# A change to a kernel

A Trainium2 kernel in raw Bass. Each change is traced through the code before it is run; then its result is given, and at the end why.

## The inputs

From the reference program:

~~~python
D_MODEL = 1024
BATCH = 1
SEQ = 256
DEPTH = 2
N_MEM = 256
EPS = 1e-6
ROPE_THETA = 10000.0
ATT_HEADS = 8
ATT_KV_HEADS = 2
ATT_HEAD_DIM = D_MODEL // ATT_HEADS
IDX_HEADS = 4
IDX_DIM = 64
TOPK_MAX = 256
Q_BLOCK = 128
GDN_HEADS = 8
GDN_DK = 128
GDN_DV = 128
CONV_K = 4
CHUNK = 64
XATT_HEADS = 4
XATT_HEAD_DIM = D_MODEL // XATT_HEADS
FF_DIM = -(-8 * D_MODEL // (3 * 256)) * 256
A_Q = ATT_HEADS * ATT_HEAD_DIM
A_KV = ATT_KV_HEADS * ATT_HEAD_DIM
I_Q = IDX_HEADS * IDX_DIM
I_K = IDX_DIM
I_W = IDX_HEADS
B_QK = GDN_HEADS * GDN_DK
B_V = GDN_HEADS * GDN_DV
B_QKV = 2 * B_QK + B_V
B_A = GDN_HEADS
B_B = GDN_HEADS
G_A = A_Q
G_B = B_V
IN_SPLITS = (A_Q, A_KV, A_KV, I_Q, I_K, I_W, B_QKV, B_A, B_B, G_A, G_B)
IN_COLS = A_Q + 2 * A_KV + I_Q + I_K + I_W + B_QKV + B_A + B_B + G_A + G_B
kernel_name = "hybrid_dsa_gdn_parallel_block"
_drawn_inputs = setup_inputs
def setup_inputs(seed: int = 0) -> dict:
    key = jax.random.key(seed)
    ks = jax.random.split(key, 24)
    f32 = jnp.float32
    def dense(k, shape, fan_in):
        return jax.random.normal(k, shape, f32) * (fan_in ** -0.5)
    def gain(k):
        return 1.0 + 0.02 * jax.random.normal(k, (DEPTH, D_MODEL), f32)
    x = jax.random.normal(ks[0], (BATCH, SEQ, D_MODEL), f32)
    mem = jax.random.normal(ks[1], (BATCH, N_MEM, D_MODEL), f32)
    offsets = jax.random.randint(ks[2], (BATCH, 1), 0, 1024, dtype=jnp.int32)
    positions = offsets + jnp.arange(SEQ, dtype=jnp.int32)[None, :]
    dt = jnp.exp(jax.random.uniform(ks[6], (DEPTH, GDN_HEADS), f32,
                                    jnp.log(0.001), jnp.log(0.1)))
    return {
        "x": x,
        "mem": mem,
        "positions": positions,
        "norm_mix_pre": gain(ks[3]),
        "w_in": dense(ks[4], (DEPTH, D_MODEL, IN_COLS), D_MODEL),
        "conv_w": 0.5 * jax.random.normal(ks[5], (DEPTH, CONV_K, B_QKV), f32),
        "a_log": jnp.log(jax.random.uniform(ks[7], (DEPTH, GDN_HEADS), f32, 1.0, 16.0)),
        "dt_bias": dt + jnp.log(-jnp.expm1(-dt)),
        "gdn_norm": 1.0 + 0.02 * jax.random.normal(ks[8], (DEPTH, GDN_DV), f32),
        "w_out": dense(ks[9], (DEPTH, A_Q, D_MODEL), A_Q),
        "norm_mix_post": gain(ks[10]),
        "norm_x_pre": gain(ks[11]),
        "norm_mem": gain(ks[12]),
        "w_xq": dense(ks[13], (DEPTH, D_MODEL, D_MODEL), D_MODEL),
        "w_xkv": dense(ks[14], (DEPTH, D_MODEL, 2 * D_MODEL), D_MODEL),
        "w_xo": dense(ks[15], (DEPTH, D_MODEL, D_MODEL), D_MODEL),
        "norm_x_post": gain(ks[16]),
        "norm_ffn_pre": gain(ks[17]),
        "w_gu": dense(ks[18], (DEPTH, D_MODEL, 2 * FF_DIM), D_MODEL),
        "w_down": dense(ks[19], (DEPTH, FF_DIM, D_MODEL), FF_DIM),
        "norm_ffn_post": gain(ks[20]),
    }
def setup_inputs(seed=0):
    import zlib
    import numpy as np
    out = dict(_drawn_inputs(seed))
    spreads = {}
    factors = {'norm_x_pre': 3.009, 'norm_x_post': 2.948, 'norm_ffn_post': 3.622}
    for name, (base, spread) in spreads.items():
        noise = np.random.default_rng([zlib.crc32(name.encode()), seed]).standard_normal(out[name].shape)
        drawn = base * np.exp(spread * noise) if base else spread * noise
        out[name] = __import__('jax').numpy.asarray(drawn.astype(out[name].dtype))
    for name, factor in factors.items():
        out[name] = (out[name] * factor).astype(out[name].dtype)
    return out
~~~

## The kernel

This version passes the check below. Parts that the changes do not touch are left out, as marked.

~~~python
from contextlib import ExitStack
import numpy as np
import concourse.bass as bass
from concourse import mybir
ALU = mybir.AluOpType
ACT = mybir.ActivationFunctionType
AX_X = mybir.AxisListType.X
F32 = mybir.dt.float32
F32R = mybir.dt.float32r
BF16 = mybir.dt.bfloat16
I32 = mybir.dt.int32
P = 128
D = 1024
KT = D // P
S = 256
TILES = S // P
# ... lines 17 to 20 left out
IDX_HEADS, IDX_DIM = 4, 64
TOPK = min(256, S // 4)
CONV_K = 4
G_HEADS = 8
# ... lines 25 to 35 left out
STREAM = (
    [("xk", i) for i in range(3)] + [("iq", 0), ("small", 0), ("k", 0), ("v", 0)]
    + [("q", i) for i in range(4)]
    + [("bk", i) for i in range(4)] + [("bq", i) for i in range(4)] + [("bv", i) for i in range(4)]
    + [("ga", i) for i in range(4)] + [("gb", i) for i in range(4)]
    + [("xk", 3), ("xv", 0)] + [("out", i) for i in range(4)] + [("xv", i) for i in range(1, 4)]
# ... lines 42 to 45 left out
HALVES = 2 * len(STREAM)
RAWS, HIGHS = 5, 4
# ... lines 48 to 58 left out
C_AFTER, C_UPTO, C_IDXBIAS, C_LEVEL = (N_FIRST + n * P for n in range(4))
N_CONST = C_LEVEL + 64 * len(LEVELS)
R_CONV, R_MEM, R_GDN, R_DT, R_ALOG = 0, 96, 104, 105, 113
N_PARAM = 121
# ... lines 63 to 72 left out
        self.marks, self.banks = {}, {}
        self.held = {}
        self.after = {}
        self.layer = 0
class Steps:
    def __init__(self, plan, sem, name):
        self.plan, self.sem, self.name, self.count = plan, sem, name, 0
    def mark(self, what):
        self.count += 1
        self.plan.marks[self.name, self.plan.layer, what] = self.count
        return 1
    def at(self, layer, what):
        return self.sem, self.plan.marks.get((self.name, layer, what), 1)
def program(nc, plan, x_in, mem_in, pos_in, weights, params, pre_gains, post_gains, consts, consts_b, m_dram, t_dram, out):
    with ExitStack() as ctx:
        top = [SBUF_START]
        def sb(name, cols, dt=F32, at=None, skip=0):
# ... lines 90 to 97 left out
        def steps(name):
            return Steps(plan, ctx.enter_context(nc.semaphore(name)), name)
        def sem(name):
            return ctx.enter_context(nc.semaphore(name))
# ... lines 102 to 111 left out
        param_t = sb("param", N_PARAM)
# ... lines 113 to 116 left out
        gates_t = sb("gates", 2 * D * TILES)
        conv_t = sb("conv", 3 * D * TILES)
        th_t = sb("th", 1024)
        sq_t = sb("sq", 1024)
# ... lines 121 to 133 left out
        gain_t = sb("post_gain", D, F32, rc_t)
# ... lines 135 to 137 left out
        psum = ctx.enter_context(nc.psum_tensor("psum", [P, 8, 512], F32))
# ... lines 139 to 144 left out
        y_parts = feat(y_high_t), feat(y_low_t)
# ... lines 146 to 148 left out
        rope = rope_t[:, :].rearrange("p (w t) -> p w t", w=4)
        ident = const_t[:, C_IDENT:C_IDENT + P]
        after = const_t[:, C_AFTER:C_AFTER + P]
        upto = const_t[:, C_UPTO:C_UPTO + P]
        idx_bias = const_t[:, C_IDXBIAS:C_IDXBIAS + P]
# ... lines 154 to 158 left out
        gates = gates_t[:, :].rearrange("p (k t) -> p k t", t=S)
        conv = conv_t[:, :].rearrange("p (k t) -> p k t", t=S)
        th = th_t[:, :].rearrange("p (b n) -> p b n", b=2)
        sq = sq_t[:, :].rearrange("p (b n) -> p b n", b=2)
        grp = lambda t: t[:, 0:2048].rearrange("p (g h n) -> p g h n", g=4, h=4)
        decay, attn, m_up = grp(decay_t), grp(attn_t), grp(m_t)
        xn = ra_t[:, :].rearrange("p (c d) -> p c d", c=TILES)
        idx_relu = ra_t[:, 0:1024].rearrange("p (h s) -> p h s", h=IDX_HEADS)
        idx_val = ra_t[:, 1024:1536].rearrange("p (c s) -> p c s", c=TILES)
        iq = rb_t[:, 0:512].rearrange("p (b t) -> p b t", b=2)
        ik = rb_t[:, 512:768]
# ... lines 170 to 178 left out
        g_after = vx_t[:, :].rearrange("p (c h n) -> p c h n", c=TILES, h=G_HEADS)
# ... lines 180 to 189 left out
        o_tok = grp(m_t)
# ... lines 191 to 201 left out
        ss, rs = tiny(2), tiny(2)
        ss2, rs2 = tiny(2), tiny(2)
# ... lines 204 to 210 stand in the diff
        ss_kq = tiny(32).rearrange("p (c b) -> p c b", c=TILES)
        rk, v_scale, d_k, m_scale, o_eps, k_scale0 = two(), two(), two(), two(), two(), tiny(8)
        half_gdn = tiny(1)
        spare = tiny(1)
        mx, nmx, psumr, pinv = (tiny(16).rearrange("p (c h) -> p c h", c=TILES) for _ in range(4))
# ... lines 216 to 226 left out
        slots = steps("slots")
        mem_high_ready, mem_low_ready = sem("mem_high_ready"), sem("mem_low_ready")
        dve_part, act_part = steps("dve_part"), steps("act_part")
# ... lines 230 to 232 left out
        pe_gdn = steps("pe_gdn")
# ... lines 234 to 236 left out
        act_copy = steps("act_copy")
        act_gate = steps("act_gate")
        act_conv = steps("act_conv")
        act_att = steps("act_att")
        act_gdn = steps("act_gdn")
        act_ff = steps("act_ff")
        dve_norm = steps("dve_norm")
        dve_rope = steps("dve_rope")
        dve_gate = steps("dve_gate")
        dve_idx = steps("dve_idx")
        dve_conv = steps("dve_conv")
        dve_att = steps("dve_att")
        dve_gdn = steps("dve_gdn")
        dve_ff = steps("dve_ff")
        pool_norm = steps("pool_norm")
# ... lines 252 to 258 stand in the diff
        def bank(what):
            return psum[:, plan.banks.get((plan.layer, what), 0), :]
# ... lines 261 to 266 left out
        def y_tile(c):
            return psum[:, 4 + 2 * c:6 + 2 * c, :].rearrange("p b n -> p (b n)")
        def cols(ap, n):
            m = ap.shape[-1]
            return ap.unsqueeze(2).broadcast_to([P, m, n])
        def heads(ap, m):
            return ap.unsqueeze(1).broadcast_to([P, m, ap.shape[-1]])
        def even(t, s):
            return t.rearrange("p h (b w c) -> p (h b) w c", w=2, c=s)[:, :, 0, :]
        def highs(act, done, upto):
            for n in range(done[0], min(upto, TOTAL)):
                act.wait_ge(raw_loaded[n % RAWS], 16 * (n // RAWS + 1))
                if n >= HIGHS:
                    act.wait_ge(slots.sem, n - HIGHS + 1)
                nc.scalar.activation(high[:, n % HIGHS, :], raw[:, n % RAWS, :], ACT.Copy).then_inc(high_ready, 1)
                done[0] = n + 1
        def lows(eng, done, upto, mine):
            for n in range(done[0], min(upto, TOTAL)):
                k = n % RAWS
                if mine(n):
                    eng.wait_ge(high_ready, n + 1)
# ... lines 288 to 304 stand in the diff
            sp.dma_start(mem_block(kx_t)[:, 0, :], mem_in[0:P]).then_inc(mem_loaded[0], 16)
            sp.dma_start(const_t[:, 0:N_FIRST], consts[:, 0:N_FIRST]).then_inc(consts_loaded, 16)
# ... lines 307 to 322 left out
        def _(pe):
            pe.wait_ge(consts_loaded, 16)
            for j in range(4):
                c, half = j // 2, j % 2
# ... lines 327 to 331 left out
            for layer in range(DEPTH):
# ... lines 333 to 336 left out
                def mark(done, what):
                    plan.after[layer, what] = used[0]
                    return done.mark(what)
                def claim(what, reader, banks=range(7)):
                    b = min(banks, key=lambda b: ((b - turn[0]) % 8))
                    turn[0] = (b + 1) % 8
                    if b in last:
                        pe.wait_ge(*last[b][0].at(layer, last[b][1]))
                    last[b] = reader
                    plan.banks[layer, what] = b
                    return psum[:, b, :]
# ... lines 348 to 380 left out
                def norm_transposes(which):
                    for c in range(TILES):
                        pe.wait_ge(*dve_norm.at(layer, ("xn", which, c)))
# ... lines 384 to 391 left out
                for i in range(2):
                    wide(("xk", i), mem_gain, (act_copy, ("xk", i)), range(4))
                norm_transposes("mix")
# ... lines 395 to 401 stand in the diff
                for c in range(TILES):
                    for k in range(KT):
                        mm = product(o[:, S + 20 * c:S + 20 * c + 20], pick(h, lambda t: t[:, k, c * P:(c + 1) * P]),
                                     pick(w, lambda t: t[:, k * P:k * P + 20]), k == 0, k == KT - 1)
                mm.then_inc(slots.sem, mark(slots, ("small", 0)))
# ... lines 407 to 417 left out
                wide(("q", 0), h, (dve_rope, ("q", 0)))
                pe.wait_ge(*dve_rope.at(layer, "iq"))
                pe.wait_ge(*dve_rope.at(layer, "ik"))
                for c in range(TILES):
# ... lines 422 to 428 stand in the diff
                                           ik[lo:lo + 64, 0:keys], start=True, stop=True)
                        mm.then_inc(pe_idx.sem, mark(pe_idx, what))
                for i in range(1, 4):
                    wide(("q", i), h, (dve_rope, ("q", i)))
                misc = psum[:, 7, :]
# ... lines 434 to 438 left out
                def gram(kind, g, other, banks):
# ... lines 440 to 442 left out
                    for i in range(4):
                        hd = 4 * hh + i
# ... lines 445 to 474 left out
                for c in range(TILES):
                    pe.wait_ge(*dve_idx.at(layer, ("bias", c)))
                    pe.wait_ge(*dve_rope.at(layer, ("q", 3)))
                    keys, n_h = (c + 1) * P, 4 // (c + 1)
                    for j in range(HEADS // n_h):
                        what = ("scores", c, j)
                        o = claim(what, (act_att, what))
                        for i in range(n_h):
                            hd = n_h * j + i
# ... lines 484 to 555 left out
                for s in LEVELS:
# ... lines 557 to 576 left out
                    for g in range(4):
# ... lines 578 to 582 left out
                        tr.then_inc(pe_gdn.sem, mark(pe_gdn, what))
                def solve(g):
                    what = ("solved", g)
                    o = claim(what, (dve_gdn, ("v_new", g)))
                    pe.wait_ge(*act_gdn.at(layer, ("t_up", LEVELS[-1], g)))
                    pe.wait_ge(*dve_gdn.at(layer, ("v_tok" if g < 2 else "rhs", g)))
                    for i in range(4):
                        mm = pe.matmul(o[:, i * P:(i + 1) * P], t_up[:, g, i, :], rhs[:, g, i, :], start=True, stop=True)
# ... lines 591 to 597 stand in the diff
                for g in range(2):
                    solve(g)
                for g in range(2):
# ... lines 601 to 606 left out
                    mm.then_inc(pe_gdn.sem, mark(pe_gdn, what))
                for g in range(2):
                    what = ("ks", g)
                    o = claim(what, (dve_gdn, what))
                    pe.wait_ge(*act_gdn.at(layer, ("state", g)))
                    for i in range(4):
                        hd = 4 * g + i
# ... lines 614 to 617 left out
                for g in range(2):
                    what = ("qs", g)
                    o = claim(what, (dve_gdn, what))
                    for i in range(4):
                        hd = 4 * g + i
                        mm = pe.matmul(o[:, i * P:(i + 1) * P], conv[:, 8 + hd, P:S], state[:, hd, :], start=True, stop=True)
                    mm.then_inc(pe_gdn.sem, mark(pe_gdn, what))
# ... lines 625 to 628 left out
                    read_out(g)
                pe.wait_ge(mem_high_ready, 4 * layer + 4)
# ... lines 631 to 637 stand in the diff
                    for i in range(2):
                        hd = 2 * j + i
                        for c in range(TILES):
                            tr = pe.transpose(o[:, i * S + c * P:i * S + (c + 1) * P], o_tok[:, 2 * c + hd // 4, hd % 4, :], ident)
                    tr.then_inc(pe_gdn.sem, mark(pe_gdn, what))
                def values(i):
                    if i % 2 == 0:
                        xv[i // 2] = [claim(("xv", c, i // 2), (act_copy, ("xv", c, i // 2)), (i + c,)) for c in range(TILES)]
# ... lines 646 to 659 stand in the diff
                norm_transposes("x")
                values(3)
                pe.wait_ge(*dve_part.at(layer, ("h_low", "x", 1, 1)))
                for i in range(4):
                    wide(("xq", i), h, (act_copy, ("xq", i)), range(4, 8))
                for c in range(TILES):
                    for j in range(2):
                        what = ("xs", c, j)
                        o = claim(what, (act_att, what), range(4))
                        pe.wait_ge(*act_copy.at(layer, ("xq", 2 * j + 1)))
                        for i in range(2):
                            hd = 2 * j + i
# ... lines 672 to 693 left out
                banks = y_banks("xo")
# ... lines 695 to 700 left out
                def down(i):
# ... lines 702 to 709 left out
                                mm.then_inc(pe_out.sem, mark(pe_out, "down"))
                        mm.then_inc(slots.sem, mark(slots, ("down", i) if k else (("down", i), "first")))
# ... lines 712 to 720 left out
        def _(act):
# ... lines 722 to 728 left out
            done = [0]
            highs(act, done, 1)
            for j in range(4):
                c, half = j // 2, j % 2
                act.wait_ge(mem_pe, j + 1)
                nc.scalar.activation(mem_feat[:, 4 * half:4 * half + 4, c * P:(c + 1) * P],
                                     psum[:, j, :].rearrange("p (k t) -> p k t", k=4), ACT.Copy).then_inc(mem_act, 1)
            def mem_highs(half):
                for k in range(4 * half, 4 * half + 4):
                    ins = nc.scalar.activation(mem_gain[0][:, k, :], mem_feat[:, k, :], ACT.Copy, scale=param_t[:, R_MEM + k:R_MEM + k + 1])
                ins.then_inc(mem_high_ready, 1)
# ... lines 740 to 743 left out
            highs(act, done, HIGHS)
            act.wait_ge(table, TABLE_STEPS)
            nc.scalar.activation(rope, angles, ACT.Sin).then_inc(tables_act, 1)
            act.wait_ge(mem_pool, 2 * TILES)
# ... lines 748 to 754 stand in the diff
                def load_pre_gain(row):
                    act.dma_start(pre_gain_t[:, :], pre_gains[layer * 3 + row:layer * 3 + row + 1, :].broadcast_to([P, D]))\
# ... lines 757 to 760 left out
                def h_highs(which):
                    for c in range(TILES):
                        for half in range(2):
# ... lines 764 to 766 left out
                            nc.scalar.activation(h[0][:, 4 * half:4 * half + 4, c * P:(c + 1) * P],
                                                 bank(what).rearrange("p (k t) -> p k t", k=4), ACT.Copy).then_inc(act_part.sem, act_part.mark(what))
# ... lines 769 to 805 left out
                def copy(out, src, producer, what, done, name, **kw):
                    high_parts(ahead(what, 3))
                    act.wait_ge(*producer.at(layer, what))
                    nc.scalar.activation(out, src, ACT.Copy, **kw).then_inc(done.sem, done.mark(name))
# ... lines 810 to 812 left out
                def keys_out(i):
                    copy(flat(kx[:, 2 * i:2 * i + 2, :]), bank(("xk", i)), slots, ("xk", i), act_copy, ("xk", i))
                keys_out(0)
                keys_out(1)
# ... lines 817 to 823 stand in the diff
                nc.scalar.activation(a_exp, param_t[:, R_ALOG:R_ALOG + 8], ACT.Exp).then_inc(act_gdn.sem, act_gdn.mark("a"))
                act.wait_ge(*dve_gate.at(layer, "abs"))
                nc.scalar.activation(ga_e, ga_abs, ACT.Exp, scale=-1.0).then_inc(act_gdn.sem, act_gdn.mark("e"))
                act.wait_ge(*dve_gate.at(layer, "w"))
                nc.scalar.activation(ga_ln, ga_w, ACT.Ln).then_inc(act_gdn.sem, act_gdn.mark("ln"))
                copy(flat(v_tok), bank(("v", 0)), slots, ("v", 0), act_copy, "v", scale=0.5)
                for c in range(TILES):
                    keys = (c + 1) * P
                    if c == 1:
                        act.wait_ge(*dve_idx.at(layer, ("score", 0)))
# ... lines 834 to 867 left out
                        .then_inc(act_conv.sem, act_conv.mark(("sq", j)))
# ... lines 869 to 877 left out
                for c in range(TILES):
                    keys, n_h = (c + 1) * P, 4 // (c + 1)
                    for j in range(HEADS // n_h):
                        high_parts(ahead(("scores", c, j), 3))
                        act.wait_ge(*dve_att.at(layer, ("max", c, j)))
                        for i in range(n_h):
                            hd = n_h * j + i
                            ins = nc.scalar.activation((p0, p1)[c][:, hd, :], bank(("scores", c, j))[:, i * keys:(i + 1) * keys], ACT.Exp,
# ... lines 886 to 903 left out
                def gate(part, i, block0):
# ... lines 905 to 924 left out
                for s in LEVELS:
                    for g in range(4):
                        copy(flat(t_up[:, g, :, :]), bank(("t_up", s, g)), pe_gdn, ("t_up", s, g), act_gdn, ("t_up", s, g))
                    if s in LEVELS:
                        mem_highs(s // 64)
                load_gain(0)
# ... lines 931 to 948 stand in the diff
                load_pre_gain(1)
# ... lines 950 to 953 left out
                for c in range(TILES):
                    for j in range(2):
                        high_parts(ahead(("xs", c, j), 3))
                        act.wait_ge(*dve_att.at(layer, ("xmax", c, j)))
                        for i in range(2):
                            hd = 2 * j + i
                            ins = nc.scalar.activation(px[:, c, hd, :], bank(("xs", c, j))[:, i * S:(i + 1) * S], ACT.Exp,
# ... lines 961 to 977 left out
                    nc.scalar.activation(th[:, i % 2, :], bank(("gate", i)), ACT.Tanh, scale=0.5).then_inc(act_ff.sem, act_ff.mark(("tanh", i)))
# ... lines 979 to 993 left out
        def _(pool):
            nc.gpsimd.memset(attn_t[:, :], 0.0).then_inc(zeros_ready, 1)
            pool.wait_ge(consts_loaded, 16)
            for c in range(TILES):
                pool.wait_ge(mem_act, c + 1)
                nc.gpsimd.tensor_tensor(rs[:, c:c + 1], ss[:, c:c + 1], eps_col, ALU.add).then_inc(mem_pool, 1)
# ... lines 1000 to 1007 stand in the diff
                    pool.wait_ge(*ready.at(layer, what))
                    nc.gpsimd.tensor_tensor(r, sums, more, ALU.add).then_inc(pool_norm.sem, pool_norm.mark(("mean", name)))
# ... lines 1010 to 1016 left out
                def postnorm(part, product):
# ... lines 1018 to 1022 left out
                                .then_inc(pool_norm.sem, pool_norm.mark(("half", part, c)))
                    for c in range(TILES):
                        low_parts(ahead(product, 2 if part == "mix" else 1))
                        if product != "down":
                            pool.wait_ge(*pool_norm.at(layer, ("half", part, c)))
# ... lines 1028 to 1034 left out
                for g in range(4):
                    c, hh = g // 2, g % 2
                    o = oscale[:, c, 4 * hh:4 * hh + 4]
# ... lines 1038 to 1055 stand in the diff
            dve.wait_ge(consts_loaded, 16)
            for c in range(TILES):
# ... lines 1058 to 1063 left out
            def then(ins):
                count[0] += 1
                ins.then_inc(table, 1)
# ... lines 1067 to 1076 left out
            def mem_lows(half, count):
                dve.wait_ge(mem_high_ready, count)
                for k in range(4 * half, 4 * half + 4):
                    ins = V.scalar_tensor_tensor(out=mem_gain[1][:, k, :], in0=mem_feat[:, k, :], scalar=param_t[:, R_MEM + k:R_MEM + k + 1],
                                                 in1=mem_gain[0][:, k, :].bitcast(F32), op0=ALU.mult, op1=ALU.subtract)
                ins.then_inc(mem_low_ready, 1)
            mem_lows(0, 1)
# ... lines 1084 to 1090 stand in the diff
            then(nc.vector.scalar_tensor_tensor(out=turns, in0=ang, scalar=-1.0, in1=ang, op0=ALU.mult, op1=ALU.max))
            then(nc.vector.tensor_scalar(angles[:, 0::2, :], turns.rearrange("p (n t) -> p n t", n=2), -1.0, PI / 2, ALU.mult, ALU.add))
# ... lines 1093 to 1098 left out
            for layer in range(DEPTH):
                plan.layer = layer
                def link(ins, done, name):
                    ins.then_inc(done.sem, done.mark(name))
                    dve.wait_ge(*done.at(layer, name))
                def prenorm(which, row):
                    dve.wait_ge(pre_loaded, 16 * (3 * layer + row + 1))
                    for c in range(TILES):
                        dve.wait_ge(*pool_norm.at(layer, ("pre", which, c)))
                        V.scalar_tensor_tensor(out=xn[:, c, :], in0=x[:, c, :], scalar=rs[:, c:c + 1], in1=pre_gain_t[:, :], op0=ALU.mult, op1=ALU.mult)\
                            .then_inc(dve_norm.sem, dve_norm.mark(("xn", which, c)))
                    for c in range(TILES):
                        for half in range(2):
                            what = ("h", which, c, half)
                            low_parts(ahead(what, 2))
                            dve.wait_ge(*act_part.at(layer, what))
                            to = slice(4 * half, 4 * half + 4), slice(c * P, (c + 1) * P)
                            V.tensor_tensor(h[1][:, to[0], to[1]], bank(what).rearrange("p (k t) -> p k t", k=4),
                                            h[0][:, to[0], to[1]].bitcast(F32), ALU.subtract).then_inc(dve_part.sem, dve_part.mark(("h_low", which, c, half)))
                def postnorm(part, product, row, final=False):
                    start = 0 if product == "down" else 512
                    if start:
                        low_parts(ahead((product, 1), 2))
# ... lines 1122 to 1139 stand in the diff
                        else:
                            ins.then_inc(dve_norm.sem, dve_norm.mark(("x", part, c)))
                            if part == "mix":
                                low_parts(ahead((product, LAST[product]), 3 + c))
                def rotate(what, key, out, blocks, cos, half, name, buf):
                    src = bank(key)[:, 0:blocks * S].rearrange("p (b t) -> p b t", b=blocks)
                    tmp = rope_tmp[:, buf, 0:blocks * S].rearrange("p (b t) -> p b t", b=blocks)
                    low_parts(ahead(key, 2))
                    dve.wait_ge(*slots.at(layer, key))
                    for lo in range(0, P, half):
                        o = lo ^ half
# ... lines 1151 to 1179 stand in the diff
                    rotate("q", ("q", i), q[:, 2 * i:2 * i + 2, :], 2, 0, 64, ("q", i), (i + 1) % 2)
                for c in range(TILES):
                    if c == 1:
                        low_parts(ahead(("logits", 0, 1), 5))
# ... lines 1184 to 1198 stand in the diff
                            rotate_q(2)
                            V.memset(spare, 0.0)
                        dve.drain()
                        V.max(top8, val)
# ... lines 1203 to 1242 left out
                for c in range(TILES):
                    keys, n_h = (c + 1) * P, 4 // (c + 1)
# ... lines 1245 to 1288 left out
                def eliminate(steps):
                    for k in steps:
# ... lines 1291 to 1295 left out
                        ins = V.tensor_tensor(rest, rest, tmp, ALU.subtract)
# ... lines 1297 to 1340 left out
                for g in range(2):
# ... lines 1342 to 1344 left out
                    V.tensor_tensor(rhs[:, 2 + g, :, :], rhs[:, 2 + g, :, :], pred, ALU.subtract).then_inc(dve_gdn.sem, dve_gdn.mark(("rhs", 2 + g)))
# ... lines 1346 to 1354 left out
                for g in range(4):
                    c, hh = g // 2, g % 2
                    s4 = slice(4 * hh, 4 * hh + 4)
# ... lines 1358 to 1365 stand in the diff
                    V.scalar_tensor_tensor(out=oscale[:, c, s4], in0=oss[:, c, s4], scalar=1.0 / DH, in1=o_eps[:, c, s4],
# ... lines 1367 to 1382 stand in the diff
                    low_parts(ahead(("xs", c, j), 2))
                    dve.wait_ge(*pe_x.at(layer, ("xs", c, j)))
                    row_max(bank(("xs", c, j)).rearrange("p (h s) -> p h s", h=2), c, 2 * j, 2, X_DH ** -0.5, ("xmax", c, j))
                def x_normalise(c, j):
                    dve.wait_ge(*act_att.at(layer, ("xs", c, j)))
# ... lines 1388 to 1391 left out
                for j in range(4):
                    low_parts(ahead(("ox", j), 2))
                    dve.wait_ge(*act_att.at(layer, ("ox", j)))
# ... lines 1395 to 1398 left out
                for i in range(FF_SLOTS):
                    low_parts(ahead(("gate", i), 2))
                    dve.wait_ge(*act_ff.at(layer, ("tanh", i)))
                    link(V.scalar_tensor_tensor(out=sq[:, i % 2, :], in0=th[:, i % 2, :], scalar=1.0, in1=bank(("gate", i)),
                                                op0=ALU.add, op1=ALU.mult), dve_ff, ("silu", i))
                    low_parts(ahead(("up", i), 2))
                    dve.wait_ge(*slots.at(layer, ("up", i)))
                    V.scalar_tensor_tensor(out=sq[:, i % 2, :], in0=sq[:, i % 2, :], scalar=0.5, in1=bank(("up", i)),
                                           op0=ALU.mult, op1=ALU.mult).then_inc(dve_ff.sem, dve_ff.mark(("ff", i)))
                    dve.wait_ge(*act_part.at(layer, ("ff", i)))
                    V.tensor_tensor(ff[1][:, i % 3, :, :].rearrange("p k t -> p (k t)"), sq[:, i % 2, :],
                                    ff[0][:, i % 3, :, :].rearrange("p k t -> p (k t)").bitcast(F32), ALU.subtract)\
                        .then_inc(dve_part.sem, dve_part.mark(("ff_low", i)))
# ... lines 1412 to 1418 stand in the diff
    return t[:, :].rearrange("p (c d) -> p c d", c=TILES)
def flat(ap):
    return ap.rearrange("p a b -> p (a b)")
# ... lines 1422 to 1442 left out
def lay_out(inputs):
    w = {k: np.asarray(v) for k, v in inputs.items()}
    stream = np.zeros((DEPTH, HALVES, P, HALF), np.float32)
    def blocks(m):
        return m.reshape(-1, P, m.shape[1]).transpose(1, 0, 2)
    for layer in range(DEPTH):
        w_in = w["w_in"][layer]
        part = lambda name: w_in[:, COL[name]:COL[name] + SIZES[name]]
# ... lines 1451 to 1472 left out
    for layer in range(DEPTH):
# ... lines 1474 to 1482 left out
    for layer in range(DEPTH):
# ... lines 1484 to 1495 left out
    plan = Plan()
    for _ in range(2):
# ... lines 1498 to 1505 left out
~~~

## The check

Each version is built for the chip and then run in the instruction-level simulator with its race detector on. The run must end, and the outputs must be finite and agree with the reference within bounds. A version can fail by a data race, a semaphore race, a deadlock, NaN or inf, wrong values, a read of memory that it has not written, or a refusal by the build. The simulator fills memory that was never written with NaN and refuses most reads of bytes that still belong to an earlier tile.

## Change 1, to the kernel above

~~~diff
--- before.py
+++ after.py
@@ -204,7 +204,9 @@
         ss2a, more = tiny(2), tiny(2)
         small = tiny(2 * 20).rearrange("p (c n) -> p c n", c=TILES)
         two = lambda: tiny(16).rearrange("p (c h) -> p c h", c=TILES)
-        ga_x, ga_abs, ga_e, ga_w, ga_ln, ga_t, ga_r, g_tok, beta = (two() for _ in range(9))
+        ga_abs, ga_w, ga_ln, ga_r, g_tok, beta = (two() for _ in range(6))
+        ga_x, ga_t, ga_e = (psum[:, 7, n:n + 16].rearrange("p (c h) -> p c h", c=TILES) for n in (64, 80, 96))
+        after_psum = psum[:, 7, P:2 * P]
         a_exp = tiny(8)
         top8 = tiny(8)
         e_last, e_cum = tiny(8), tiny(8)
@@ -252,7 +254,6 @@
         x_ready = sem("x_ready")
         table = sem("table")
         pool_gdn = steps("pool_gdn")
-        pool_part = steps("pool_part")
         pre_loaded = sem("pre_loaded")
         t_cleared, m_stored, m_gathered, t_scattered, t_loaded = (sem(n) for n in ("t_cleared", "m_stored", "m_gathered", "t_scattered", "t_loaded"))
         zeros_ready = sem("zeros_ready")
@@ -288,17 +289,20 @@
                     eng.tensor_tensor(low[:, k, :], raw[:, k, :], high[:, n % HIGHS, :].bitcast(F32), ALU.subtract).then_inc(low_ready[k], 1)
                 done[0] = n + 1
         def vector_low(n):
-            return n % 3 == 2
+            part, i = STREAM[n % HALVES // 2]
+            if n < 6:
+                return n % 3 == 2
+            if part in ("bk", "bq", "bv"):
+                return False
+            if part == "xk" and i < 3 or part == "xv" and i > 0 or (part, i) in (("xo", 3), ("gate", 0), ("up", 0)):
+                return True
+            return n % (2 if part in ("gate", "up", "down") else 4) == 1
         def pool_low(n):
             return not vector_low(n)
         def diagonal(dram, b):
             return bass.AP(dram.tensor, b * BLOCK * (MATS * P + 1), [[P, MATS], [MATS * P, BLOCK], [1, BLOCK]])
         def ahead(what, extra):
-            return plan.after.get((plan.layer, what), 0) + extra + HIGHS - 3
-        def y_low(eng, layer, done, j):
-            eng.wait_ge(*act_part.at(layer, ("y", j)))
-            eng.tensor_tensor(flat(y_parts[1][:, 2 * j:2 * j + 2, :]), flat(y[:, 2 * j:2 * j + 2, :]),
-                              flat(y_parts[0][:, 2 * j:2 * j + 2, :]).bitcast(F32), ALU.subtract).then_inc(done.sem, done.mark(("y_low", j)))
+            return plan.after.get((plan.layer, what), 0) + extra
         block = ctx.enter_context(nc.Block())
         @block.sync
         def _(sp):
@@ -395,7 +399,7 @@
                 wide(("xk", 2), mem_gain, (act_copy, ("xk", 2)), range(4))
                 pe.wait_ge(*dve_part.at(layer, ("h_low", "mix", 1, 1)))
                 wide(("iq", 0), h, (dve_rope, "iq"))
-                o = claim(("small", 0), (act_copy, "small"))
+                o = claim(("small", 0), (dve_gate, "x"))
                 n = HALF_AT["small", 0]
                 wide_half(o[:, 0:S], n, h).then_inc(slots.sem, mark(slots, "ik"))
                 w = weights_here(n + 1)
@@ -422,7 +426,7 @@
                     keys = (c + 1) * P
                     for odd in range(2):
                         what = ("logits", c, odd)
-                        o = claim(what, (act_att, what))
+                        o = claim(what, (dve_idx, ("score", c)) if odd else (act_att, what))
                         lo = 64 * odd
                         for b in range(2):
                             mm = pe.matmul(o[:, b * keys:(b + 1) * keys], iq[lo:lo + 64, b, c * P:(c + 1) * P],
@@ -591,7 +595,7 @@
                     mm.then_inc(pe_gdn.sem, mark(pe_gdn, what))
                 def read_out(g):
                     what = ("o", g)
-                    o = claim(what, (act_gdn, ("o", g)))
+                    o = claim(what, (dve_gdn if g >= 2 else act_gdn, ("o", g)))
                     for i in range(4):
                         mm = pe.matmul(o[:, i * P:(i + 1) * P], attn[:, g, i, :], v_new[:, g, i, :], start=True, stop=True)
                     mm.then_inc(pe_gdn.sem, mark(pe_gdn, what))
@@ -631,7 +635,7 @@
                 wide(("xk", 3), mem_gain, (act_copy, ("xk", 3)), range(4))
                 for j in range(G_HEADS // 2):
                     what = ("yb", j)
-                    o = claim(what, (dve_gdn, what), range(4, 8))
+                    o = claim(what, (dve_part, ("y_low", j)), ((4, 6, 5, 7)[j],))
                     if j % 2 == 0:
                         for g in (j // 2, 2 + j // 2):
                             pe.wait_ge(*dve_gdn.at(layer, ("o_norm", g)))
@@ -646,14 +650,14 @@
                     tall("xv", i, mem_gain, xv[i // 2])
                 xv = {}
                 values(0)
-                pe.wait_ge(*pool_part.at(layer, ("y_low", 1)))
-                y_banks = lambda part: [[claim((part, c, half), (dve_norm, ("x", part, c)), (4 + 2 * c + half,))
-                                         for c in range(TILES)] for half in range(2)]
-                banks = y_banks("out")
+                y_half = lambda part, half: [claim((part, c, half), (dve_norm, ("x", part, c)), (4 + 2 * c + half,)) for c in range(TILES)]
+                y_banks = lambda part: [y_half(part, half) for half in range(2)]
+                pe.wait_ge(*dve_part.at(layer, ("y_low", 1)))
+                banks = [y_half("out", 0)]
                 for i in range(4):
                     if i == 1:
-                        pe.wait_ge(*pool_part.at(layer, ("y_low", 2)))
                         pe.wait_ge(*dve_part.at(layer, ("y_low", 3)))
+                        banks.append(y_half("out", 1))
                     tall("out", i, y_parts, banks[i // 2])
                 values(1)
                 values(2)
@@ -748,7 +752,7 @@
             act.wait_ge(mem_act, TILES)
             for layer in range(DEPTH):
                 plan.layer = layer
-                high_parts = lambda upto: highs(act, done, upto)
+                high_parts = lambda upto: highs(act, done, upto + HIGHS - 3)
                 def square_x(which, c):
                     nc.scalar.activation(xn[:, c, :], x[:, c, :], ACT.Square, scale=D ** -0.5, accum_out=ss[:, c:c + 1])\
                         .then_inc(act_norm.sem, act_norm.mark(("ss", which, c)))
@@ -817,7 +821,7 @@
                 h_highs("mix")
                 keys_out(2)
                 high_parts(ahead(("small", 0), 3))
-                act.wait_ge(*dve_rope.at(layer, ("cos", "ik")))
+                act.wait_ge(*dve_rope.at(layer, "ik"))
                 copy(small, bank(("small", 0))[:, S:S + 40].rearrange("p (c n) -> p c n", c=TILES), slots, ("small", 0), act_copy, "small")
                 act.wait_ge(*act_copy.at(layer, "small"))
                 nc.scalar.activation(beta, small[:, :, 12:20], ACT.Tanh, scale=0.5).then_inc(act_gdn.sem, act_gdn.mark("beta"))
@@ -931,18 +935,19 @@
                 for g in range(2):
                     copy(flat(state[:, 4 * g:4 * g + 4, :]), bank(("state", g)), pe_gdn, ("state", g), act_gdn, ("state", g))
                 for g in range(4):
-                    copy(flat(o_tok[:, g, :, :]), bank(("o", g)), pe_gdn, ("o", g), act_gdn, ("o", g))
                     if g >= 2:
+                        high_parts(ahead(("o", g), 3))
                         act.wait_ge(*dve_gdn.at(layer, ("o", g)))
                         act.wait_ge(*dve_gdn.at(layer, ("oss", g - 2)))
                     else:
+                        copy(flat(o_tok[:, g, :, :]), bank(("o", g)), pe_gdn, ("o", g), act_gdn, ("o", g))
                         act.wait_ge(*act_gdn.at(layer, ("o", g)))
                         act.wait_ge(*dve_gdn.at(layer, ("rhs", 2 + g)))
                     nc.scalar.activation(th[:, g % 2, :], flat(o_tok[:, g, :, :]), ACT.Square).then_inc(act_gdn.sem, act_gdn.mark(("o_sq", g)))
                 keys_out(3)
                 for j in range(G_HEADS // 2):
                     act.wait_ge(*dve_gdn.at(layer, ("y", j)))
-                    nc.scalar.activation(flat(y_parts[0][:, 2 * j:2 * j + 2, :]), flat(y[:, 2 * j:2 * j + 2, :]), ACT.Copy)\
+                    nc.scalar.activation(flat(y_parts[0][:, 2 * j:2 * j + 2, :]), bank(("yb", j)), ACT.Copy)\
                         .then_inc(act_part.sem, act_part.mark(("y", j)))
                     if j == 1:
                         high_parts(ahead(("xk", 3), 4))
@@ -1000,8 +1005,8 @@
                 pool.wait_ge(mem_pool, 2 * c + 1)
                 nc.gpsimd.tensor_tensor(rs[:, c:c + 1], rs[:, c:c + 1], neghalf[:, 0:1], ALU.pow).then_inc(mem_pool, 1)
             done = [0]
-            low_parts = lambda upto: lows(nc.gpsimd, done, upto, pool_low)
-            low_parts(HIGHS)
+            low_parts = lambda upto: lows(nc.gpsimd, done, upto + HIGHS - 3, pool_low)
+            low_parts(3)
             for layer in range(DEPTH):
                 plan.layer = layer
                 def rsqrt(sums, r, ready, what, name, more=eps_col):
@@ -1038,18 +1043,14 @@
                     low_parts(ahead(("o", g), 2))
                     pool.wait_ge(*dve_gdn.at(layer, ("o_mean", g)))
                     nc.gpsimd.tensor_tensor(o, o, neghalf[:, 0:4], ALU.pow).then_inc(pool_gdn.sem, pool_gdn.mark(("o_scale", g)))
-                low_parts(ahead(("xk", 3), 3))
-                for j in range(3):
-                    y_low(pool, layer, pool_part, j)
-                    if j == 1:
-                        low_parts(ahead(("xk", 3), 4))
+                low_parts(ahead(("xk", 3), 4))
                 postnorm("mix", "out")
                 low_parts(ahead(("out", 3), 2))
                 prenorm("x", ("out", 3))
                 postnorm("x", "xo")
                 prenorm("ffn")
                 postnorm("ffn", "down")
-                low_parts((layer + 1) * HALVES + HIGHS)
+                low_parts((layer + 1) * HALVES + 3)
         @block.vector
         def _(dve):
             V = nc.vector
@@ -1084,7 +1085,7 @@
             mem_lows(1, 2)
             done = [0]
             low_parts = lambda upto: lows(V, done, upto, vector_low)
-            low_parts(HIGHS)
+            low_parts(3)
             then(nc.vector.tensor_scalar(ang, ang, PI_BELOW, -PI_BELOW, ALU.min, ALU.max))
             for n, sgn in enumerate((C_SGN_A, C_SGN_I)):
                 then(nc.vector.tensor_scalar(angles[:, 2 * n + 1, :], ang[:, n * S:(n + 1) * S], const_t[:, sgn:sgn + 1], None, ALU.mult))
@@ -1122,18 +1123,18 @@
                         dve.wait_ge(gain_loaded, 16 * (3 * layer + row + 1))
                         for c in range(TILES):
                             dve.wait_ge(*act_norm.at(layer, ("ss2a", part, c)))
-                            V.tensor_tensor(xn[:, c, 0:start], y_tile(c)[:, 0:start], gain_t[:, 0:start], ALU.mult)\
+                            V.tensor_tensor(y_tile(c)[:, 0:start], y_tile(c)[:, 0:start], gain_t[:, 0:start], ALU.mult)\
                                 .then_inc(dve_norm.sem, dve_norm.mark(("scaled_a", part, c)))
                     low_parts(ahead(product, 1))
                     if not start:
                         dve.wait_ge(gain_loaded, 16 * (3 * layer + row + 1))
                     for c in range(TILES):
                         dve.wait_ge(*act_norm.at(layer, ("ss2", part, c)))
-                        V.tensor_tensor(xn[:, c, start:D], y_tile(c)[:, start:D], gain_t[:, start:D], ALU.mult)\
+                        V.tensor_tensor(y_tile(c)[:, start:D], y_tile(c)[:, start:D], gain_t[:, start:D], ALU.mult)\
                             .then_inc(dve_norm.sem, dve_norm.mark(("scaled", part, c)))
                         dve.wait_ge(*dve_norm.at(layer, ("scaled", part, c)))
                         dve.wait_ge(*pool_norm.at(layer, ("post", part, c)))
-                        ins = V.scalar_tensor_tensor(out=x[:, c, :], in0=xn[:, c, :], scalar=rs2[:, c:c + 1], in1=x[:, c, :],
+                        ins = V.scalar_tensor_tensor(out=x[:, c, :], in0=y_tile(c), scalar=rs2[:, c:c + 1], in1=x[:, c, :],
                                                      op0=ALU.mult, op1=ALU.add)
                         if final:
                             ins.then_inc(x_ready, 1)
@@ -1151,29 +1152,32 @@
                         V.tensor_tensor(tmp[lo:lo + half], src[o:o + half],
                                         rope[o:o + half, cos + 1, :].unsqueeze(1).broadcast_to([half, blocks, S]), ALU.mult)\
                             .then_inc(dve_rope.sem, dve_rope.mark(("partner", name, lo)))
-                    link(V.tensor_tensor(out, src, heads(rope[:, cos, :], blocks), ALU.mult), dve_rope, ("cos", name))
-                    link(V.tensor_tensor(out, out, tmp, ALU.add), dve_rope, name)
+                    dve.wait_ge(*dve_rope.at(layer, ("partner", name, P - half)))
+                    link(V.tensor_tensor(src, src, heads(rope[:, cos, :], blocks), ALU.mult), dve_rope, ("cos", name))
+                    link(V.tensor_tensor(out, src, tmp, ALU.add), dve_rope, name)
                 prenorm("mix", 0)
                 dve.wait_ge(tables_act, 1)
                 rotate("iq", ("iq", 0), iq, 2, 2, 32, "iq", 0)
                 rotate("ik", ("small", 0), ik.unsqueeze(1), 1, 2, 32, "ik", 1)
+                link(V.tensor_copy(after_psum, after), dve_gate, "after")
                 dve.wait_ge(*act_copy.at(layer, "small"))
-                link(V.tensor_tensor(ga_x, small[:, :, 4:12], heads(param_t[:, R_DT:R_DT + 8], TILES), ALU.add), dve_gate, "x")
-                link(V.scalar_tensor_tensor(out=ga_abs, in0=ga_x, scalar=-1.0, in1=ga_x, op0=ALU.mult, op1=ALU.max), dve_gate, "abs")
+                link(V.tensor_tensor(ga_x, bank(("small", 0))[:, S:S + 40].rearrange("p (c n) -> p c n", c=TILES)[:, :, 4:12], heads(param_t[:, R_DT:R_DT + 8], TILES), ALU.add), dve_gate, "x")
+                link(V.tensor_scalar(ga_abs, ga_x, -1.0, None, ALU.mult), dve_gate, "minus")
+                link(V.tensor_tensor(ga_abs, ga_x, ga_abs, ALU.max), dve_gate, "abs")
                 dve.wait_ge(*act_gdn.at(layer, "e"))
                 link(V.tensor_scalar(ga_w, ga_e, 1.0, None, ALU.add), dve_gate, "w")
                 link(V.scalar_tensor_tensor(out=ga_t, in0=ga_w, scalar=-1.0, in1=ga_e, op0=ALU.add, op1=ALU.subtract), dve_gate, "t")
                 link(V.reciprocal(ga_r, ga_w), dve_gate, "r")
                 link(V.tensor_tensor(ga_t, ga_t, ga_r, ALU.mult), dve_gate, "t2")
                 dve.wait_ge(*act_gdn.at(layer, "ln"))
-                link(V.tensor_tensor(ga_t, ga_ln, ga_t, ALU.subtract), dve_gate, "log1p")
-                link(V.scalar_tensor_tensor(out=ga_t, in0=ga_x, scalar=0.0, in1=ga_t, op0=ALU.max, op1=ALU.add), dve_gate, "softplus")
+                link(V.tensor_tensor(ga_ln, ga_ln, ga_t, ALU.subtract), dve_gate, "log1p")
+                link(V.scalar_tensor_tensor(out=ga_t, in0=ga_x, scalar=0.0, in1=ga_ln, op0=ALU.max, op1=ALU.add), dve_gate, "softplus")
                 link(V.scalar_tensor_tensor(out=g_tok, in0=ga_t, scalar=-1.0, in1=heads(a_exp, TILES), op0=ALU.mult, op1=ALU.mult), dve_gate, "g")
+                for c in range(TILES):
+                    V.tensor_tensor(g_after[:, c, :, :], heads(after_psum, G_HEADS), cols(g_tok[:, c, :], P), ALU.mult)\
+                        .then_inc(dve_gate.sem, dve_gate.mark(("g_after", c)))
                 link(V.tensor_scalar(beta, beta, 0.5, 0.5, ALU.mult, ALU.add), dve_gate, "beta")
                 V.tensor_scalar(half_gdn, param_t[:, R_GDN:R_GDN + 1], 0.5, None, ALU.mult).then_inc(dve_gate.sem, dve_gate.mark("half_gdn"))
-                for c in range(TILES):
-                    V.tensor_tensor(g_after[:, c, :, :], heads(after, G_HEADS), cols(g_tok[:, c, :], P), ALU.mult)\
-                        .then_inc(dve_gate.sem, dve_gate.mark(("g_after", c)))
                 rotate("k", ("k", 0), kT, 2, 0, 64, "k", 0)
                 rotate("q0", ("q", 0), q[:, 0:2, :], 2, 0, 64, ("q", 0), 1)
                 def rotate_q(i):
@@ -1184,15 +1188,16 @@
                         rotate_q(1)
                     keys = (c + 1) * P
                     val = idx_val[:, c, 0:keys]
-                    diag = idx_val[:, c, c * P:(c + 1) * P]
                     low_parts(ahead(("logits", c, 1), 2))
                     dve.wait_ge(*act_att.at(layer, ("logits", c, 0)))
                     dve.wait_ge(*act_att.at(layer, ("logits", c, 1)))
-                    link(V.tensor_scalar(val, idx_relu[:, 0, 0:keys], small[:, c, 0:1], None, ALU.mult), dve_idx, ("w0", c))
+                    acc = bank(("logits", c, 1))[:, 0:keys]
+                    acc_diag = acc[:, c * P:(c + 1) * P]
+                    link(V.tensor_scalar(acc, idx_relu[:, 0, 0:keys], small[:, c, 0:1], None, ALU.mult), dve_idx, ("w0", c))
+                    link(V.tensor_tensor(acc_diag, acc_diag, idx_bias, ALU.add), dve_idx, ("future", c))
                     for hd in range(1, IDX_HEADS):
-                        link(V.scalar_tensor_tensor(out=val, in0=idx_relu[:, hd, 0:keys], scalar=small[:, c, hd:hd + 1], in1=val,
+                        link(V.scalar_tensor_tensor(out=val if hd == 3 else acc, in0=idx_relu[:, hd, 0:keys], scalar=small[:, c, hd:hd + 1], in1=acc,
                                                     op0=ALU.mult, op1=ALU.add), dve_idx, ("score", c) if hd == 3 else ("w", c, hd))
-                    V.tensor_tensor(diag, diag, idx_bias, ALU.add)
                     for n in range(TOPK // 8):
                         low_parts(min(ahead(("logits", 0, 1), 2 + (14 * c + n) * 2 // 5), ahead(("bk", 1), 3)))
                         if c == 1 and n == 4:
@@ -1358,8 +1363,8 @@
                     if g == 3:
                         o_norm(0)
                     if g >= 2:
-                        dve.wait_ge(*act_gdn.at(layer, ("o", g)))
-                        V.tensor_tensor(flat(o_tok[:, g, :, :]), flat(o_tok[:, g, :, :]), sq[:, g % 2, :], ALU.add)\
+                        dve.wait_ge(*pe_gdn.at(layer, ("o", g)))
+                        V.tensor_tensor(flat(o_tok[:, g, :, :]), bank(("o", g)), sq[:, g % 2, :], ALU.add)\
                             .then_inc(dve_gdn.sem, dve_gdn.mark(("o", g)))
                     dve.wait_ge(*act_gdn.at(layer, ("o_sq", g)))
                     link(V.tensor_reduce(oss[:, c, s4], th[:, g % 2, :].rearrange("p (h n) -> p h n", h=4), AX_X, ALU.add), dve_gdn, ("oss", g))
@@ -1367,16 +1372,22 @@
                                            op0=ALU.mult, op1=ALU.add).then_inc(dve_gdn.sem, dve_gdn.mark(("o_mean", g)))
                 for g in (2, 1, 3):
                     o_norm(g)
+                def y_low(j):
+                    dve.wait_ge(*act_part.at(layer, ("y", j)))
+                    V.tensor_tensor(flat(y_parts[1][:, 2 * j:2 * j + 2, :]), bank(("yb", j)),
+                                    flat(y_parts[0][:, 2 * j:2 * j + 2, :]).bitcast(F32), ALU.subtract).then_inc(dve_part.sem, dve_part.mark(("y_low", j)))
                 for j in range(G_HEADS // 2):
                     low_parts(ahead(("yb", j), 2))
                     dve.wait_ge(*pe_gdn.at(layer, ("yb", j)))
                     dve.wait_ge(*act_gate.at(layer, ("gb", j)))
-                    link(V.scalar_tensor_tensor(out=th[:, j % 2, :], in0=flat(gates[:, 8 + 2 * j:10 + 2 * j, :]), scalar=1.0,
-                                                in1=bank(("yb", j)), op0=ALU.add, op1=ALU.mult), dve_gdn, ("yb", j))
-                    y2 = flat(y[:, 2 * j:2 * j + 2, :])
-                    V.scalar_tensor_tensor(out=y2, in0=th[:, j % 2, :], scalar=half_gdn, in1=y2, op0=ALU.mult, op1=ALU.add)\
+                    o = bank(("yb", j))
+                    link(V.scalar_tensor_tensor(out=o, in0=flat(gates[:, 8 + 2 * j:10 + 2 * j, :]), scalar=1.0,
+                                                in1=o, op0=ALU.add, op1=ALU.mult), dve_gdn, ("yb", j))
+                    V.scalar_tensor_tensor(out=o, in0=o, scalar=half_gdn, in1=flat(y[:, 2 * j:2 * j + 2, :]), op0=ALU.mult, op1=ALU.add)\
                         .then_inc(dve_gdn.sem, dve_gdn.mark(("y", j)))
-                y_low(dve, layer, dve_part, 3)
+                    if j >= 1:
+                        y_low(j - 1)
+                y_low(3)
                 postnorm("mix", "out", 0)
                 prenorm("x", 1)
                 def x_max(c, j):
@@ -1412,7 +1423,7 @@
                     if i in (3, 4):
                         mem_lows(i - 3, 4 * layer + i + 2)
                 postnorm("ffn", "down", 2, final=True)
-                low_parts((layer + 1) * HALVES + HIGHS)
+                low_parts((layer + 1) * HALVES + 3)
 CONV_SLOTS = [(part, i) for part in ("bk", "bq", "bv") for i in range(4)]
 LAST = {"out": 3, "xo": 3, "down": FF_SLOTS - 1}
 def mem_block(t):
~~~

### Trace

1. Hunks in order.
 - `ga_x, ga_t, ga_e` move to PSUM bank 7, columns 64 to 111; `after_psum` takes bank 7, columns 128 to 255.
 - `pool_part` goes. `vector_low` gets a new split. `ahead` loses `HIGHS - 3` (1), which ACT and Pool add back and DVE does not.
 - New bank readers: `small` to `dve_gate "x"`, odd logits to `dve_idx score`, `o` for g>=2 to `dve_gdn`, `yb` to banks 4, 6, 5, 7 with `y_low`.
 - `out` halves are claimed in two stages.
 - ACT waits on rope `"ik"`, skips the copies of `o` 2 and 3, and reads `bank(("yb", j))`.
 - Pool drops `y_low`; end-of-layer lows become `+3`.
 - DVE: postnorm, rope, gate arithmetic, index score and y run in place in PSUM.

2. Operand legality. `"x"` takes the small bank and `param_t`. `"minus"` takes `ga_x` alone. `"abs"` takes `ga_x` (PSUM) and `ga_abs` (SBUF). `"t"`: `ga_w` SBUF, `ga_e` PSUM. `"t2"`: `ga_t` PSUM, `ga_r` SBUF. `"log1p"`: `ga_ln` SBUF, `ga_t` PSUM. `"softplus"`: `ga_x` PSUM, `ga_ln` SBUF. `g_after`: `after_psum` and `g_tok` SBUF. The PSUM page of the Trainium skill lets a VectorE instruction take at most one PSUM tensor, written with 4-byte dtypes. Every instruction keeps to one, as do postnorm (`y_tile` with gain or x), the rope, the score (`idx_relu` with acc) and the y steps.

3. Does bank 7 collide during the gate work? ACT writes `ga_e` after `dve_gate "abs"`, and DVE's next instruction waits for `act_gdn "e"`. ACT's `ln` touches only SBUF. PE claims `range(7)` by default; `misc = psum[:, 7, :]` is written after `wide(("q", 3))`. The q1 claim takes the bank after small, seven claims on: small p, k p+1, v p+2, q0 p+3, logits p+4, p+5, p+6, p, then q1 p+1. Its reader is `dve_rope "k"`, issued after both `g_after` writes. So `misc` comes later. In layer 1 the `after` copy follows DVE's own final reads of banks 6 and 7 and its `h_low` reads. The lines of `misc` and `norm_transposes` are partly left out; nothing printed opens a conflict.

4. Small bank. PE writes 0:256 and then 256:296; `rotate` waits for `slots ("small", 0)`, the whole. ACT copies columns 256:296 after rope `"ik"`, when DVE is finished there. DVE then waits `act_copy "small"` and reads the same bank for `"x"`. Release is on `"x"`. Ordered throughout.

5. Rope in place. For half=32 the partners are lo 0, 32, 64, 96, and the wait is on `P - half` = 96, the last; for half=64 it is 64. Then src is overwritten and linked, and `out = src + tmp`. No read of an old src remains.

6. Index score. DVE waits for both `act_att` logits, so ACT has read the odd bank before acc is written. w0, bias, hd 1, hd 2 are linked in acc, hd 3 writes `val` and marks `("score", c)`, the claimed reader. Does the earlier bias alter values? A permitted entry gets its bias one stage sooner; a masked one is dominated either way. `val` is then read after the link and a drain.

7. Could the new odd-logit reader block? L11 sits in bank p; its next claim is after q1, q2, q3 and three more. Before score 1, DVE asks lows to L01+5: index after+4, whose high needs slots at after+1, the first half of q1. q1's claim needs only rope k. No cycle.

8. Low split and reach. Layer 0: n=2 and 5 on DVE; `low_parts(3)` covers 2, Pool reaches 4, and the h steps ask 4+2=6, covering 5. In layer 1 the first six halves all fall to DVE. It does three at layer end. Half 3 is done at `ahead(("h", "mix", 0, 0), 2)`, after DVE waits for the pre-norm. Could ACT be stuck in `keys_out(1)` before squaring x? Only lines 810 to 812 and 769 to 805 can hold the squares: `keys_out(1)` is directly followed by `h_highs("mix")`, which itself needs xn, so the squares precede. Half 3 is then reached.

9. Middle of the stream. Positions: out ends at half 74. DVE at c=0 of the mix postnorm now asks up to 77, so the highest high is 76; before it asked to 78 with 77 its own (77%3=2). The demand fell. For yb, after(xk3)=64, DVE asks 66, covering 65 (65%4=1), used by `values(0)`; ACT reaches 68 in `keys_out(3)`, needing slots 64. Halves 62 and 63 are Pool's, reached at `ahead(("o", g), 2)`+1 = 65. bk, bq and bv are all Pool's, whose reach is unchanged. xv3 is covered by the h x steps with extra 2, gate 0 and up 0 by theirs. Each low wait precedes the matching PE wait.

10. `low_ready[k]` now mixes engines more. Half n+5 writes slot k only after slot reuse, which follows PE's wait for n, so the counts stay ordered as far as printed; the slot wait itself is left out.

11. Output o. For g=2, 3 DVE waits `pe_gdn ("o", g)`, reads the bank plus `sq` and writes `o_tok`, which shares `m_t`; PE's earlier `m_up` reads are complete by then. ACT squares after `dve_gdn ("o", g)`. PE's claim uses the same mark.

12. y. DVE writes bank yb twice in place, the first write linked. ACT reads it after `("y", j)`. `y_low(j - 1)` waits `act_part ("y", j-1)`, and at that time ACT may be on bank j, a different one. Banks: j0=4, j1=6, j2=5, j3=7. PE waits `y_low 1` and takes 4 and 6 for out half 0; at i=1 it waits `y_low 3` and takes 5 and 7. `banks[0]` serves i=0, 1 and `banks[1]` i=2, 3. While PE writes 4 and 6, DVE and ACT are on 5 and 7.

13. Postnorm in place. First half banks 4 and 6 are scaled after `ss2a`, while PE writes 5 and 7. The second half waits `ss2`, and the final read waits `("scaled", part, c)`, later than both `scaled_a` marks. The ACT squares are left out, but the split sums `ss2a` and `ss2` match the halves.

14. Forecast: no fault is established. The riskiest access is `after_psum` and the gate tiles in bank 7 beside PE's `misc`; the q1 claim on `dve_rope "k"` closes it, with `g_after` in front of it. Residual risk lies in left-out waits and in the changed low split. A pass is expected.

Verdict before the run: it passes the check (chance of passing: 80 in 100).

### Result

The version passed the check. It also gave the right result on a Trainium2 chip.

## Why change 1 passed

A near version failed with a data race:

~~~text
RaceCondition: Single-core race (core 0)
WRITE(psum) without proper synchronization with prior op READ(psum) which is DVE instruction #35, but this WRITE is only synchronized with DVE instructions through #33.
Prior Instruction I-11834 : DVE TensorTensor wait:S[slots]>=8 out=[dt.float32@sb_region_c_73_set:[[1024, 32], [1, 512]]] in=[dt.float32@psum_set+131584:[[4096, 32], [1, 512]], dt.float32@sb_rope_tables_56_set+33536:[[1024, 32], [0, 2], [1, 256]]] op=AluOpType.mult  update:S[dve_rope]++1
[cut]
~~~

From that version to this one:

~~~diff
--- before.py
+++ after.py
@@ -1153,4 +1153,5 @@
                                         rope[o:o + half, cos + 1, :].unsqueeze(1).broadcast_to([half, blocks, S]), ALU.mult)\
                             .then_inc(dve_rope.sem, dve_rope.mark(("partner", name, lo)))
+                    dve.wait_ge(*dve_rope.at(layer, ("partner", name, P - half)))
                     link(V.tensor_tensor(src, src, heads(rope[:, cos, :], blocks), ALU.mult), dve_rope, ("cos", name))
                     link(V.tensor_tensor(out, src, tmp, ALU.add), dve_rope, name)
~~~

The rotation now overwrites its own input. The four partner multiplies of `iq` each read a 32-partition slice of `src` in PSUM, and the `("cos", name)` multiply then writes all of `src`. The kernel before the change sent that product to `out` in SBUF, so nothing overwrote `src`, and the link on `("cos", name)` stood before `out, out, tmp` read `tmp`.

The line that keeps the new form right is `dve.wait_ge(*dve_rope.at(layer, ("partner", name, P - half)))`. For half=32 the last partner is lo=96. Its mark is the highest of the four counts, so the wait covers all of them.

The near version differs by that line alone. Its message names as prior a DVE multiply behind `S[slots]>=8`. The `psum_set+131584` offset is 32 × 4096 + 512: partition 32, bank 1, 512 columns. The table offset 33536 is 32 × 1024 + 768, the row `cos + 1` = 3. That is the lo=0 partner of `iq`, reading from o=32. The write is synchronised only through #33, before #35. The writer is cut from the message; it is likely the in-place `cos` multiply.

The deciding rule is the message's: a later DVE write needs a wait or an explicit drain covering the earlier DVE read. The Trainium skill's VectorE page measures only the read-after-write case. The near version on a chip: not run.

The trace in hindsight. The forecast was right. Step 5 decided it: it names the wait on 96 (64 for half=64) before src is overwritten, the only line the near version lacks, though it does not say why the last mark covers the others. Step 14 ranked bank 7 as riskiest and left the rope unnamed. Step 6 is wrong in one count: the bias was added after hd 3 and now follows w0, so it comes three stages sooner, not one; its conclusion does not hang on that. Step 3 (`misc`, transposes), step 6 (the size of `idx_bias`), step 8 (where the squares stand), step 10 (the slot wait), step 11 (`m_up` reads complete) and step 13 (the squares behind `ss2a`) rested on left-out lines or a guess. The pass settles the low split's progress and the values within the bounds for the inputs run.

To carry over. When a VectorE result is redirected onto a PSUM operand that earlier VectorE instructions read in slices, check for a wait on the last of those reads before the in-place write, even on the same queue.
